# A change to a kernel

A Trainium2 kernel in raw Bass. Each change is traced through the code before it is run; then its result is given, and at the end why.

## The inputs

From the reference program:

~~~python
D_MODEL = 1024
BATCH = 1
SEQ = 256
DEPTH = 2
GRID_W = 64
CTX_LEN = 256
HEAD_DIM = 64
A_HEADS = 6
A_KV_HEADS = 2
A_GROUP = A_HEADS // A_KV_HEADS
WINDOW = 128
B_HEADS = 4
B_NOPE = 64
B_ROPE = 32
B_V = 64
B_Q_LORA = 256
B_KV_LORA = 128
C_HEADS = 6
C_KV_HEADS = 2
C_GROUP = C_HEADS // C_KV_HEADS
Q_BLOCK = 128
N_EXPERTS = 16
EXPERT_FF = 1024
CAPACITY_FACTOR = 2
N_BRANCHES = 3
ROPE_THETA = 10000.0
LN_EPS = 1e-5
RMS_EPS = 1e-6
ALPHA = (2 * DEPTH) ** 0.25
BETA = (8 * DEPTH) ** -0.25
A_SCALE = HEAD_DIM ** -0.5
B_SCALE = (B_NOPE + B_ROPE) ** -0.5
C_SCALE = HEAD_DIM ** -0.5
A_Q_W = A_HEADS * HEAD_DIM
A_KV_W = A_KV_HEADS * HEAD_DIM
C_Q_W = C_HEADS * HEAD_DIM
C_KV_W = C_KV_HEADS * HEAD_DIM
B_O_W = B_HEADS * B_V
IN_SIZES = (A_Q_W, A_KV_W, A_KV_W, B_Q_LORA, B_KV_LORA, B_ROPE, C_Q_W, C_KV_W, C_KV_W, N_BRANCHES * D_MODEL)
IN_W = sum(IN_SIZES)
BRANCH_W = A_Q_W + B_O_W + C_Q_W
kernel_name = "hybrid_diffusion_prefix_trunk"
def setup_inputs(seed: int = 0) -> dict:
    key = jax.random.key(seed)
    ks = jax.random.split(key, 24)
    nrm = lambda k, shape, scale: jax.random.normal(k, shape, jnp.float32) * scale
    gain = lambda k, shape: 1.0 + 0.02 * jax.random.normal(k, shape, jnp.float32)
    L = DEPTH
    return {
        "x": nrm(ks[0], (BATCH, SEQ, D_MODEL), 1.0),
        "c": nrm(ks[1], (BATCH, D_MODEL), 1.0),
        "ctx": nrm(ks[2], (BATCH, CTX_LEN, D_MODEL), 1.0),
        "c_ctx": nrm(ks[3], (D_MODEL,), 1.0),
        "w_ada": nrm(ks[4], (L, D_MODEL, 6 * D_MODEL), 0.5 * D_MODEL ** -0.5),
        "b_ada": nrm(ks[5], (L, 6 * D_MODEL), 0.01),
        "w_in": nrm(ks[6], (L, D_MODEL, IN_W), D_MODEL ** -0.5),
        "a_sink": nrm(ks[7], (L, A_HEADS), 0.5),
        "b_q_norm": gain(ks[8], (L, B_Q_LORA)),
        "b_kv_norm": gain(ks[9], (L, B_KV_LORA)),
        "b_w_uq": nrm(ks[10], (L, B_Q_LORA, B_HEADS * (B_NOPE + B_ROPE)), B_Q_LORA ** -0.5),
        "b_w_ukv": nrm(ks[11], (L, B_KV_LORA, B_HEADS * (B_NOPE + B_V)), B_KV_LORA ** -0.5),
        "c_q_norm": gain(ks[12], (L, HEAD_DIM)),
        "c_k_norm": gain(ks[13], (L, HEAD_DIM)),
        "w_branch": nrm(ks[14], (L, BRANCH_W, D_MODEL), A_Q_W ** -0.5),
        "w_out": nrm(ks[15], (L, D_MODEL, D_MODEL), BETA * D_MODEL ** -0.5),
        "ln1_g": gain(ks[16], (L, D_MODEL)),
        "ln1_b": nrm(ks[17], (L, D_MODEL), 0.01),
        "w_router": nrm(ks[18], (L, D_MODEL, N_EXPERTS), D_MODEL ** -0.5),
        "w_gate": nrm(ks[19], (L, N_EXPERTS, D_MODEL, EXPERT_FF), D_MODEL ** -0.5),
        "w_up": nrm(ks[20], (L, N_EXPERTS, D_MODEL, EXPERT_FF), D_MODEL ** -0.5),
        "w_down": nrm(ks[21], (L, N_EXPERTS, EXPERT_FF, D_MODEL), BETA * EXPERT_FF ** -0.5),
        "ln2_g": gain(ks[22], (L, D_MODEL)),
        "ln2_b": nrm(ks[23], (L, D_MODEL), 0.01),
    }
def setup_inputs(seed=0):
    import zlib
    import numpy as np
    out = dict(_drawn_inputs(seed))
    spreads = {}
    factors = {'ctx': 6.727,
     'c_ctx': 2.87,
     'b_ada': 8.0,
     'a_sink': 64.0,
     'b_q_norm': 8.0,
     'b_kv_norm': 8.0,
     'b_w_uq': 8.0,
     'b_w_ukv': 3.611,
     'c_q_norm': 8.0,
     'c_k_norm': 8.0,
     'ln1_b': 3.912,
     'ln2_b': 4.062}
    for name, (base, spread) in spreads.items():
        noise = np.random.default_rng([zlib.crc32(name.encode()), seed]).standard_normal(out[name].shape)
        drawn = base * np.exp(spread * noise) if base else spread * noise
        out[name] = __import__('jax').numpy.asarray(drawn.astype(out[name].dtype))
    for name, factor in factors.items():
        out[name] = (out[name] * factor).astype(out[name].dtype)
    return out
~~~

## The kernel

This version passes the check below. Parts that the changes do not touch are left out, as marked.

~~~python
import concourse.bass as bass
# ... lines 2 to 7 stand in the diff
P = 128
D = 1024
KT = D // P
DEPTH = 2
HD = 64
HEADS_A, HEADS_B = 6, 4
QK_B, ROPE_B = 96, 32
EXPERTS, CAP = 16, 32
ALPHA = (2 * DEPTH) ** 0.25
SCALE_AC, SCALE_B = HD ** -0.5, QK_B ** -0.5
LN_EPS, RMS_EPS = 1e-5, 1e-6
RING, SLOT = 8, 2048
ADA_BANK, TURN_BANK = 7, 6
GATE_COL = 1696
CHUNKS = {0: [(0, 512)], 1: [(512, 512)], 2: [(1056, 512)], 3: [(1024, 32), (1568, 128)]}
BRANCH_TILES = [(0, 3), (3, 5), (5, 8)]
SH1, SC1, G1, SH2, SC2, G2 = range(6)
C_ID, C_MASK, C_ROPE, C_IOTA, C_ALL = 0, 128, 640, 1024, 1056
# ... lines 26 to 28 left out
             ("P", 2, 0), ("TA", 3), ("P", 2, 1), ("TC", 0), ("P", 2, 2), ("TC", 1), ("P", 2, 3), ("TC", 2),
             ("TC", 3)]
PAIRS = [("A", 0), ("A", 2), ("A", 4), ("B", 0), ("B", 2), ("C", 0), ("C", 2), ("C", 4)]
def trunk(nc, x, c, ctx_in, c_ctx, w_ada, b_ada, w_in, a_sink, b_q_norm, b_kv_norm, b_w_uq, b_w_ukv, c_q_norm,
          c_k_norm, w_branch, w_out, ln1_g, ln1_b, w_router, w_gate, w_up, w_down, ln2_g, ln2_b, consts, out):
    es = ExitStack()
    with es:
        def sb(name, shape):
# ... lines 37 to 54 stand in the diff
        wr = sb("wr", [P, KT, EXPERTS])
        sink = sb("sink", [P, HEADS_A])
        nsink = sb("nsink", [P, HEADS_A])
        eps = sb("eps", [P, 2])
        krr = sb("krr", [P, 4, ROPE_B])
        small = sb("small", [P, 96])
        stats = sb("stats", [P, 2, 6])
        affn = sb("affn", [P, 2, 32])
        posn = sb("posn", [P, 2, 32])
        max8 = sb("max8", [32, 8])
        psum = es.enter_context(nc.psum_tensor("psum", [P, 8, 512], F32))
        mod_all = nc.dram_tensor("mod_all", (DEPTH, 2, 48, P), F32).ap()
        def part(t, at, *shape):
            n = 1
            for s in shape:
                n *= s
            v = t[:, at:at + n]
            if len(shape) == 2:
                v = v.rearrange("p (a b) -> p a b", b=shape[1])
            if len(shape) == 3:
                v = v.rearrange("p (a b c) -> p a b c", b=shape[1], c=shape[2])
            return v
        ident = cst[:, C_ID:C_ID + P]
        iota1 = cst[:, C_IOTA:C_IOTA + CAP]
        qT = {"A": part(A, 0, 6, 512), "C": part(A, 3072, 6, 512), "B": part(A, 6144, 4, 512)}
        kT = {"A": part(A, 8192, 512), "C": part(A, 8704, 512), "B": part(A, 9216, 4, 512)}
        V = {"A": part(A, 11264, 4, P), "C": part(A, 11776, 4, P), "B": part(A, 12288, 4, 256)}
        merged = part(A, 0, 4, D)
        mT = part(A, 4096, KT, 512)
        xsT = part(A, 0, KT, 1024)
        sil = part(A, 8192, 2, 512)
        hid = part(A, 9216, 2, 512)
        hidT = part(A, 10240, 2, 512)
        ysb = part(A, 11264, 2, 512)
        qpad = part(B, 0, 2, 768)
        knat = part(B, 1536, 2, P)
        cqn = part(B, 1792, 2, 384)
        qbn = part(B, 2560, 2, 384)
        kbn = part(B, 3328, 2, 384)
        oT = part(B, 0, KT, 512)
        YG = part(B, 0, 4, D)
        uq = part(PR, 0, 2, 384)
        ukv = part(PR, 768, 512)
# ... lines 98 to 103 stand in the diff
        m1, m2, sq, xg = (part(W, 512 * i, 512) for i in range(4))
# ... lines 105 to 112 stand in the diff
        topT = part(W, 3072, 4, 256)
        ohw = part(hT[:, :, :].rearrange("p a b -> p (a b)"), 0, 4, 512)
        ohT = part(hT[:, :, :].rearrange("p a b -> p (a b)"), 2048, 8, 256)
        bank_filled = [sem(f"bank_filled{b}") for b in range(8)]
        bank_drained = [sem(f"bank_drained{b}") for b in range(8)]
        slot_filled = [sem(f"slot_filled{s}") for s in range(RING)]
        slot_free = [sem(f"slot_free{s}") for s in range(RING)]
        consts_in = sem("consts_in")
        c_in = sem("c_in")
        zeros_set = sem("zeros_set")
        x_in = sem("x_in")
        proj_par_in = sem("proj_par_in")
        norm_par_in = sem("norm_par_in")
        router_in = sem("router_in")
        sink_in = sem("sink_in")
        bias_in = sem("bias_in")
        mod_stored = sem("mod_stored")
# ... lines 130 to 135 stand in the diff
        cqn_ready = sem("cqn_ready")
        qkb_ready = sem("qkb_ready")
        qk_ready = sem("qk_ready")
        pads_zero = sem("pads_zero")
        max_ready = sem("max_ready")
        prob_ready = sem("prob_ready")
        gate_used = sem("gate_used")
        merged_ready = sem("merged_ready")
# ... lines 144 to 155 left out
        y_used = sem("y_used")
        out_stored = sem("out_stored")
        dve_step = sem("dve_step")
        act_step = sem("act_step")
        pool_step = sem("pool_step")
        block = es.enter_context(nc.Block())
        groups = {}
# ... lines 163 to 169 stand in the diff
            return b
        def drained(eng, key):
            b, _, n = groups[key]
            eng.wait_ge(bank_drained[b], n)
        def second(eng, key):
            b, _, n = groups[key]
            eng.wait_ge(bank_drained[b], n - 1)
            return b
        def streams(l):
            return [0, 1] if l < DEPTH - 1 else [1]
        def tiles(l):
# ... lines 181 to 186 stand in the diff
            return 32 * (2 * l + s) if l == 0 else 64
        ADA_LATER = [(0, 1), (0, 2), (1, 0), (1, 1), (1, 2)]
        QKV_TURNS = 16
        ada_due = {}
        for n in range(8 * len(ADA_LATER)):
            at = n if n < QKV_TURNS else QKV_TURNS + (n - QKV_TURNS) * 11 // 4
            which = ADA_LATER[n // 8]
            ada_due.setdefault(at, {})["products"] = which + (n % 8,)
            if n % 8 == 7:
                ada_due.setdefault(at, {})["move"] = which
                ada_due.setdefault(at + 2, {})["turn"] = which
                if which[1] == 2:
                    ada_due.setdefault(at + 4, {})["rows"] = which[0]
        @block.tensor
        def _(pe):
            def begin(key, takers=1, bank=None):
                b = turn[0] % 6 if bank is None else bank
                if bank is None:
                    turn[0] += 1
                if drains[b]:
                    pe.wait_ge(bank_drained[b], drains[b])
                fills[b] += 1
                drains[b] += takers
                groups[key] = (b, fills[b], drains[b])
                return b
            def end(ins, b):
# ... lines 213 to 224 stand in the diff
                    ins.then_inc(slot_free[n % RING], 1)
                    event = (slot_free[n % RING], frees[n % RING])
                freed[n] = event
            def mm(o, a, b, start=True, stop=True):
                return nc.tensor.matmul(o, a, b, start=start, stop=stop, skip_group_check=True)
            def ada_products(l, third, k):
                if k == 0:
                    begin(("ada", l, third), bank=ADA_BANK)
                n, w = piece(w_ada[l, k * P:(k + 1) * P, third * 2048:(third + 1) * 2048], 2048)
                for g in range(4):
                    ins = mm(psum[32 * g:32 * g + 32, ADA_BANK, :], cs[:, k, :], w[:, 512 * g:512 * g + 512],
                             k == 0, k == KT - 1)
                if k == KT - 1:
                    free(n, event=end(ins, ADA_BANK))
                else:
                    free(n, ins)
            def ada_turn(l, third):
                drained(pe, ("ada", l, third))
                b = begin(("adaT", l, third), bank=TURN_BANK)
                for j in range(4):
                    ins = nc.tensor.transpose(psum[:, b, P * j:P * j + P], modrow[:, P * j:P * j + P], ident)
                end(ins, b)
            def ada_rows(l):
                pe.wait_ge(mod_cols, 3 * l + 3)
                b = begin(("adaR", l), bank=TURN_BANK)
                end(nc.tensor.transpose(psum[0:96, b, 0:P], modcol[:, l, :, :].rearrange("p s c -> p (s c)"), ident), b)
# ... lines 251 to 266 left out
            def qkv(l):
                held, turns = None, 0
                for step in QKV_STEPS:
                    kind, t = step[0], step[-1]
                    cut = l == DEPTH - 1 and t < 2
                    if kind == "P":
# ... lines 273 to 278 left out
                        lo = 384 if cut and ch in (0, 2) else 0
                        if ch == 1:
                            drained(pe, ("hT", l, t, 0))
                            drained(pe, ("hT", l, t, 1))
# ... lines 283 to 285 left out
                        event = end(ins, b)
# ... lines 287 to 295 left out
                    if kind == "U":
                        drained(pe, ("N", l, t))
# ... lines 298 to 321 left out
            def attention(l, s, step):
                nk = 2 if s == 0 else 4
                us = units(l, s)
                for i in range(len(us) + 5):
                    if i < len(us):
                        u, j, h, q = us[i]
                        br, head = PAIRS[j][0], PAIRS[j][1] + h
                        t = 2 * s + q
                        b = begin(("S", l, s, u))
                        if br == "B":
                            mm_in = qT["B"][0:QK_B, head, t * P:(t + 1) * P], kT["B"][0:QK_B, head, 0:nk * P]
                        else:
                            mm_in = qT[br][:, head, t * P:(t + 1) * P], kT[br][:, 0:nk * P]
                        if i == 0:
                            for tt in range(4):
                                drained(pe, ("TBk", l, tt))
                                drained(pe, ("TAr", l, tt))
                                drained(pe, ("TCr", l, tt))
                                if not (l == DEPTH - 1 and tt < 2):
                                    for name in ("TBq", "TAq", "TCq"):
                                        drained(pe, (name, l, tt))
                        end(mm(psum[:, b, 0:nk * P], *mm_in), b)
# ... lines 344 to 350 left out
                    if i >= 5 and us[i - 5][0] % 4 == 3:
                        u, j, _, _ = us[i - 5]
                        for v in range(u - 3, u + 1):
                            drained(pe, ("T", l, s, v))
                        b = begin(("O", l, s, j))
                        br, h0 = PAIRS[j]
                        for k in range(nk):
                            for h in (0, 1):
                                col = HD * (h0 + h if br == "B" else (h0 + h) // 3)
                                p = pT[:, (2 * j + h) % 3, :].rearrange("p (k q) -> p k q", q=256)
                                ins = mm(psum[HD * h:HD * h + HD, b, 0:256], V[br][:, k, col:col + HD], p[:, k, :],
# ... lines 362 to 390 stand in the diff
                for i in range(len(ts) + 3):
                    if i < len(ts):
                        t = ts[i]
                        pe.wait_ge(merged_ready, first_tile(l) + i + 1)
                        for j in (0, 1):
                            transposes(("M", l, t, j),
                                       [merged[:, t, k * P:(k + 1) * P] for k in range(4 * j, 4 * j + 4)])
                    if 1 <= i <= len(ts):
                        t = ts[i - 1]
                        if wo is None:
                            wo = [piece([w_out[l, 512 * h:512 * h + 512, 512 * n:512 * n + 512]], 4, 512)
                                  for n in (0, 1) for h in (0, 1)]
                        drained(pe, ("M", l, t, 0))
                        drained(pe, ("M", l, t, 1))
                        for n in (0, 1):
                            b = begin(("Y", l, t, n))
                            for k in range(KT):
                                ins = mm(psum[:, b, :], mT[:, k, t * P:(t + 1) * P], wo[2 * n + k // 4][1][:, k % 4, :],
                                         k == 0, k == KT - 1)
                            event = end(ins, b)
                        if i == len(ts):
                            for m, _ in wo:
                                free(m, event=event)
                    if 2 <= i <= len(ts) + 1:
                        pe.wait_ge(x_ready, 2 * first_tile(l) + i - 1)
                        x_transposes("h2T", l, ts[i - 2])
                    if i >= 3:
                        t = ts[i - 3]
                        drained(pe, ("h2T", l, t, 0))
                        drained(pe, ("h2T", l, t, 1))
# ... lines 421 to 435 left out
            def choose(l):
# ... lines 437 to 445 left out
                pe.wait_ge(onehot_ready, first_tile(l) + len(tiles(l)))
                gather(l, 0)
                pe.wait_ge(weighted_ready, first_tile(l) + len(tiles(l)))
                for t in tiles(l):
                    transposes(("OT", l, t), [ohw[:, t, g * P:(g + 1) * P] for g in range(4)])
            def experts(l):
                M = CAP * len(streams(l))
                G = P // M
                Wd = D // G
                def into(e):
                    bg = begin(("HG", l, e))
                    bu = begin(("HU", l, e))
                    if e in (0, 8):
                        for k in range(KT):
                            for s in streams(l):
                                drained(pe, ("XS", l, k, s, e // 8))
# ... lines 462 to 475 left out
                def down(e):
                    drained(pe, ("HT", l, e))
# ... lines 478 to 490 left out
                def scatter(g):
                    if g == 0:
                        for t in tiles(l):
                            drained(pe, ("OT", l, t))
# ... lines 495 to 516 left out
            b = begin("c", bank=ADA_BANK)
            end(nc.tensor.transpose(psum[:, b, 0:2 * KT], cin[:, :], ident[0:2 * KT, 0:2 * KT]), b)
            pe.wait_ge(bias_in, 32)
            b = begin("bias", bank=TURN_BANK)
            end(nc.tensor.transpose(psum[:, b, 0:48 * DEPTH], bias_rows[:, :], ident[0:48 * DEPTH, 0:48 * DEPTH]), b)
            for k in range(KT):
# ... lines 523 to 525 left out
            for l in range(DEPTH):
                for t in range(4):
# ... lines 528 to 530 left out
                    else:
                        pe.wait_ge(x_ready, 2 * first_tile(l - 1) + len(tiles(l - 1)) + t + 1)
                    x_transposes("hT", l, t)
                qkv(l)
                for s in streams(l):
                    step = attention(l, s, step)
                gates(l)
                project_and_route(l)
                choose(l)
# ... lines 540 to 546 stand in the diff
                    sp.dma_start(dst, src).then_inc(slot_filled[n % RING], 16)
                    continue
                if len(src) == 1:
                    sp.dma_start(dst, src[0].rearrange("(k p) n -> p k n", p=P)).then_inc(slot_filled[n % RING], 16)
                    continue
                at = 0
                for i, s in enumerate(src):
                    w = s.shape[1]
                    ins = sp.dma_start(dst[:, :, at:at + w], s.rearrange("(k p) n -> p k n", p=P))
# ... lines 556 to 559 left out
                    else:
                        ins.then_inc(slot_filled[n % RING], 16)
                    at += w
            sp.wait_ge(x_ready, 2 * first_tile(DEPTH))
            sp.dma_start(out.rearrange("b (t p) d -> p (b t) d", p=P), X[:, 2:4, :]).then_inc(out_stored, 16)
            sp.wait_ge(out_stored, 16)
        @block.gpsimd
        def _(pool):
# ... lines 568 to 570 left out
            pool.dma_start(X[:, 0:2, :], ctx_in.rearrange("b (t p) d -> p (b t) d", p=P)).then_inc(x_in, 16)
            pool.dma_start(X[:, 2:4, :], x.rearrange("b (t p) d -> p (b t) d", p=P)).then_inc(x_in, 16)
            def store_rows(l):
                drained(pool, ("adaR", l))
# ... lines 575 to 577 left out
            def norm_par(l, second):
# ... lines 579 to 587 left out
                at = 0
# ... lines 589 to 595 left out
            for l in range(DEPTH):
# ... lines 597 to 605 left out
                pool.dma_start(part(PR, 1664, HD), row(c_q_norm[l, :])).then_inc(proj_par_in, 16)
                pool.dma_start(part(PR, 1728, HD), row(c_k_norm[l, :])).then_inc(proj_par_in, 16)
# ... lines 608 to 614 left out
                pool.wait_ge(mod_stored, 16 * DEPTH)
                norm_par(l, False)
                pool.wait_ge(x_ready, 2 * first_tile(l) + len(tiles(l)))
                norm_par(l, True)
                M = CAP * len(streams(l))
                Wd = D * M // P
                for e in range(EXPERTS):
# ... lines 622 to 627 left out
                    for n in range(P // M):
                        for i, s in enumerate(streams(l)):
                            at = n * M + i * CAP
# ... lines 631 to 634 left out
        def _(act):
            act.dma_start(cin[0:KT, :], c_ctx.rearrange("(k p) -> k p", p=P)).then_inc(c_in, 16)
            act.dma_start(cin[KT:2 * KT, :], c[0, :].rearrange("(k p) -> k p", p=P)).then_inc(c_in, 16)
# ... lines 638 to 642 left out
            def run(ins):
                steps[0] += 1
                ins.then_inc(act_step, 1)
# ... lines 646 to 651 left out
            def ada_move(l, third):
# ... lines 653 to 655 left out
                nc.scalar.copy(modrow[:, :], psum[:, b, :]).then_inc(bank_drained[b], 1)
            def ada_hook(step):
# ... lines 658 to 660 left out
                if "rows" in due:
# ... lines 662 to 664 left out
                    nc.scalar.copy(mod_rows[:, :], psum[0:96, b, 0:P]).then_inc(bank_drained[b], 1)
# ... lines 666 to 675 left out
            def qkv(l):
                turns = 0
                for step in QKV_STEPS:
                    kind, t = step[0], step[-1]
                    cut = l == DEPTH - 1 and t < 2
                    cols = slice(t * P, (t + 1) * P)
# ... lines 682 to 701 left out
                    if kind == "P" and step[1] == 3:
                        b = filled(act, ("P", l, 3, t))
                        nc.scalar.copy(V["C"][:, t, :], psum[:, b, 32:160]).then_inc(bank_drained[b], 1)
                    if kind == "P" and step[1] == 2:
                        b = filled(act, ("P", l, 2, t))
                        lo = 384 if cut else 0
# ... lines 708 to 727 left out
                    if kind in ("TA", "TC"):
                        if not cut:
# ... lines 730 to 735 left out
                            nc.scalar.copy(kT[kind[1]][:, cols], psum[:, b, 256:384]).then_inc(bank_drained[b], 1)
                        else:
                            b = filled(act, (kind + "r", l, t))
                            nc.scalar.copy(kT[kind[1]][:, cols], psum[:, b, 0:P]).then_inc(bank_drained[b], 1)
            def attention(l, s, step):
                nk = 2 if s == 0 else 4
                us = units(l, s)
                for i in range(len(us) + 5):
                    if i < len(us):
                        u, j, h, q = us[i]
                        br, head = PAIRS[j][0], PAIRS[j][1] + h
# ... lines 747 to 760 left out
                    if 3 <= i < len(us) + 3:
# ... lines 762 to 764 left out
                        if hd >= 3:
                            filled(act, ("O", l, s, (hd - 3) // 2))
                        p = pT[:, hd % 3, :].rearrange("p (k q) -> p k q", q=256)
                        nc.scalar.copy(p[:, 0:nk, q * P:(q + 1) * P],
                                       psum[:, b, 0:nk * P].rearrange("p (k q) -> p k q", k=nk)) \
                            .then_inc(bank_drained[b], 1)
                    if i >= 5 and us[i - 5][0] % 4 == 3:
                        j = us[i - 5][1]
                        b = filled(act, ("O", l, s, j))
                        nc.scalar.copy(oT[:, j, 256 * s:256 * s + 256], psum[:, b, 0:256]) \
# ... lines 775 to 782 left out
            for l in range(DEPTH):
                n_gates = 6 * first_tile(l)
                for t in range(4):
                    if t == 0:
                        act.wait_ge(mod_cols, 1 if l == 0 else 6)
                    modulated("hT", l, t, SC1, SH1)
                qkv(l)
                if l == 0:
# ... lines 791 to 806 stand in the diff
                        for j in (0, 1):
                            b = filled(act, ("M", l, ts[i], j))
                            nc.scalar.copy(mT[:, 4 * j:4 * j + 4, ts[i] * P:(ts[i] + 1) * P],
                                           psum[:, b, :].rearrange("p (k q) -> p k q", k=4)) \
                                .then_inc(bank_drained[b], 1)
                    if 2 <= i <= len(ts) + 1:
                        if i == 2:
                            act.wait_ge(mod_cols, 3 * (l + 1))
                        modulated("h2T", l, ts[i - 2], SC2, SH2)
                    if i >= 3:
                        t = ts[i - 3]
                        col = 16 * (t // 2 - streams(l)[0])
# ... lines 819 to 823 left out
                    if 1 <= i <= len(ts):
                        norm_root(2 * first_tile(l) + i)
                M = CAP * len(streams(l))
                def gathered(half):
                    for k in range(KT):
                        for i, s in enumerate(streams(l)):
                            b = filled(act, ("XS", l, k, s, half))
                            dst = xsT[:, k, 8 * half * M:8 * half * M + 8 * M] \
                                .rearrange("p (e m) -> p e m", m=M)[:, :, CAP * i:CAP * i + CAP]
                            nc.scalar.activation(dst, psum[:, b, 0:256].rearrange("p (e m) -> p e m", m=CAP),
# ... lines 834 to 842 left out
                for e in range(EXPERTS):
# ... lines 844 to 852 left out
                    nc.scalar.copy(hidT[:, e % 2, 0:Wd], psum[:, b, 0:Wd]).then_inc(bank_drained[b], 1)
# ... lines 854 to 856 left out
        def _(dve):
            steps = [0]
            V_ = nc.vector
            def run(ins):
                steps[0] += 1
                ins.then_inc(dve_step, 1)
                dve.wait_ge(dve_step, steps[0])
            def mark(sem):
                V_.engine_nop().then_inc(sem, 1)
            def ada_columns(l, third):
                b = filled(dve, ("adaT", l, third))
                src = psum[:, b, :].rearrange("p (j g r) -> p g j r", j=4, g=4)
                bias = bias_cols[:, 48 * l + 16 * third:48 * l + 16 * third + 16].rearrange("p (g j) -> p g j", g=4)
                dst = modcol[:, l, :, 16 * third:16 * third + 16]
                for s in (0, 1):
                    ins = V_.tensor_tensor(dst[:, s, :].rearrange("p (g j) -> p g j", g=4), src[:, :, :, s], bias,
                                           ALU.add)
                run(ins)
                mark(bank_drained[b])
                if third != 1:
                    at = 8 if third == 0 else 0
# ... lines 878 to 892 left out
            def rope(t, xin, outs, h, half):
                at = C_ROPE + 192 * (t - 2) + (0 if half == 16 else 128)
# ... lines 895 to 903 left out
                for z in (0, 1):
                    ins = V_.tensor_tensor(o5[:, :, :, z, :], x5[:, :, :, 1 - z, :],
# ... lines 906 to 920 left out
            def qkv(l):
                turns = 0
                for step in QKV_STEPS:
# ... lines 924 to 930 left out
                    if kind == "P" and step[1] == 1:
# ... lines 932 to 940 left out
                        V_.scalar_tensor_tensor(cqn[:, i, 0:256], psum[:, b, 128:384], small[:, 20:21],
                                                gain_cq[:, 0:256], ALU.mult, ALU.mult).then_inc(rms_taken, 1)
                        V_.scalar_tensor_tensor(cqn[:, i, 256:384], psum[:, b, 384:512], small[:, 21:22],
                                                gain_cq[:, 256:384], ALU.mult, ALU.mult).then_inc(cqn_ready, 1)
                        mark(bank_drained[b])
                    if kind == "P" and step[1] == 3:
# ... lines 947 to 949 left out
                        else:
                            rope(t, psum[:, b, 0:ROPE_B], [(krr[:, t, :], lambda v: v[:, 0:ROPE_B])], 1, 8)
                            mark(bank_drained[b])
                    if kind == "U":
# ... lines 954 to 957 left out
                        if not cut:
                            b = filled(dve, ("UQ", l, t))
                            src = psum[:, b, 0:384].rearrange("p (h d) -> p h d", h=4)
                            if t < 2:
                                V_.tensor_copy(qb, src).then_inc(bank_drained[b], 1)
                            else:
# ... lines 964 to 967 left out
                                mark(bank_drained[b])
# ... lines 969 to 972 left out
                        drained(dve, ("P", l, 3, t))
                        V_.tensor_copy(kb[:, :, HD:], krr[:, t, :].unsqueeze(1).to_broadcast([P, 4, ROPE_B])) \
                            .then_inc(qkb_ready, 1)
                    if kind == "P" and step[1] == 0:
# ... lines 977 to 986 left out
                        mark(bank_drained[b])
                        mark(qk_ready)
                    if kind == "P" and step[1] == 2:
# ... lines 990 to 1001 left out
                        mark(bank_drained[b])
# ... lines 1003 to 1020 left out
            def attention(l, s, step):
                nk = 2 if s == 0 else 4
                us = units(l, s)
                for i in range(len(us) + 5):
                    if i < len(us):
                        u, j, h, q = us[i]
                        br, head = PAIRS[j][0], PAIRS[j][1] + h
# ... lines 1028 to 1033 left out
                        if br == "A":
                            V_.tensor_scalar(small[:, c4:c4 + 1], small[:, c4 + 3:c4 + 4], SCALE_AC,
                                             nsink[:, head:head + 1], ALU.mult, ALU.min).then_inc(max_ready, 1)
# ... lines 1037 to 1043 left out
                    if 1 <= i < len(us) + 1:
                        u, j, h, q = us[i - 1]
                        c4 = 64 + 4 * (u % 4)
                        drained(dve, ("S", l, s, u))
# ... lines 1048 to 1051 left out
                        V_.tensor_scalar(prob[:, u % 4, 0:nk * P], prob[:, u % 4, 0:nk * P],
                                         small[:, c4 + 2:c4 + 3], None, ALU.mult).then_inc(prob_ready, 1)
# ... lines 1054 to 1065 left out
            def project(l, i):
# ... lines 1067 to 1070 left out
                    for n in (0, 1):
                        b = filled(dve, ("Y", l, t, n))
                        ins = V_.tensor_tensor(lt[:, 512 * n:512 * n + 512], psum[:, b, :],
                                               gate_of[t // 2][:, 512 * n:512 * n + 512], ALU.mult)
                        ins.then_inc(bank_drained[b], 1)
                    drained(dve, ("Y", l, t, 1))
                    run(V_.scalar_tensor_tensor(lt, X[:, t, :], ALPHA, lt, ALU.mult, ALU.add))
                    layer_norm(l, t, 2 * first_tile(l) + i, lt)
            def affinity(l, i):
# ... lines 1080 to 1083 left out
                drained(dve, ("R", l, t))
# ... lines 1085 to 1087 left out
            def route(l):
# ... lines 1089 to 1099 left out
                mark(bank_drained[b])
# ... lines 1101 to 1105 left out
                V_.tensor_tensor(topT[0:R, 3, :], topT[0:R, 3, :], topT[0:R, 2, :], ALU.mult).then_inc(pos_ready, 1)
                b = filled(dve, ("PT", l))
                run(V_.tensor_copy(posn[:, :, 0:R], psum[:, b, 0:2 * R].rearrange("p (i r) -> p i r", i=2)))
                mark(bank_drained[b])
# ... lines 1110 to 1115 left out
                dve.wait_ge(onehot_ready, first_tile(l) + len(tiles(l)))
                for t in tiles(l):
                    col = 16 * (t // 2 - S0)
                    V_.tensor_tensor(ohw[:, t, :].rearrange("p (e m) -> p e m", m=CAP),
                                     onehot[:, t, :].rearrange("p (e m) -> p e m", m=CAP),
                                     affn[:, t % 2, col:col + 16].unsqueeze(2).to_broadcast([P, EXPERTS, CAP]),
                                     ALU.mult).then_inc(weighted_ready, 1)
            def experts(l):
                M = CAP * len(streams(l))
                Wd = D * M // P
                dve.wait_ge(norm_par_in, 160 * l + 160)
                def scatter(g):
                    for i, t in enumerate(tiles(l)):
                        for n in (0, 1):
                            b = filled(dve, ("SC", l, g, t, n))
                            cols = slice(512 * n, 512 * n + 512)
                            V_.tensor_tensor(X[:, t, cols], X[:, t, cols], psum[:, b, :], ALU.add) \
                                .then_inc(bank_drained[b], 1)
                        drained(dve, ("SC", l, g, t, 1))
                        if g == 3:
                            layer_norm(l, t, 2 * first_tile(l) + len(tiles(l)) + i, X[:, t, :])
                for e in range(EXPERTS + 1):
                    if e < EXPERTS:
                        b = filled(dve, ("HU", l, e))
                        drained(dve, ("HG", l, e))
# ... lines 1141 to 1144 left out
                        mark(bank_drained[b])
                    if e == 4:
                        for s in streams(l):
                            filled(dve, ("XS", l, KT - 1, s, 1))
                        for t in tiles(l):
                            run(V_.tensor_scalar(X[:, t, :], X[:, t, :], ALPHA, None, ALU.mult))
                    if e >= 5 and e % 4 == 1:
                        scatter(e // 4 - 1)
                    if e >= 1:
# ... lines 1154 to 1156 left out
                        V_.tensor_tensor(ysb[:, (e - 1) % 2, 0:Wd], psum[:, b, 0:Wd], gate_y[:, 0:Wd], ALU.mult) \
                            .then_inc(y_ready, 1)
                        mark(bank_drained[b])
# ... lines 1160 to 1162 left out
            V_.tensor_copy(bias_cols[:, :], psum[:, b, 0:48 * DEPTH]).then_inc(bank_drained[b], 1)
            drained(dve, "bias")
            ada_columns(0, 0)
            step = QKV_TURNS
            for l in range(DEPTH):
                dve.wait_ge(sink_in, 16 * (l + 1))
                run(V_.tensor_scalar(nsink[:, :], sink[:, :], -1.0, None, ALU.mult))
                for t in range(4):
                    modulated(l, t)
                qkv(l)
                if l == 0:
                    ada_hook(QKV_TURNS - 1)
# ... lines 1175 to 1197 stand in the diff
        "c_q_norm", "c_k_norm", "w_branch", "w_out", "ln1_g", "ln1_b", "w_router", "w_gate", "w_up", "w_down",
        "ln2_g", "ln2_b"]
def tables():
    import numpy as np
    grid_w, window = 64, 128
    t = np.zeros((P, C_ALL), np.float32)
    t[:, C_ID:C_ID + P] = np.eye(P)
    for q in (0, 1):
        pos = q * P + np.arange(P)
        far = np.abs(pos[:, None] - np.arange(256)[None, :]) > window
        t[:, C_MASK + 256 * q:C_MASK + 256 * q + 256] = np.where(far, -1e30, 0.0)
        at = C_ROPE + 192 * q
        for half in (16, 8):
            freqs = (np.float32(10000.0) ** (-np.arange(half, dtype=np.float32) / half)).astype(np.float32)
            for axis, p in enumerate((pos // grid_w, pos % grid_w)):
                ang = p.astype(np.float32)[:, None] * freqs
                a = at + 2 * half * axis
                t[:, a:a + 2 * half] = np.concatenate([np.cos(ang), np.cos(ang)], 1)
                t[:, a + 4 * half:a + 6 * half] = np.concatenate([-np.sin(ang), np.sin(ang)], 1)
            at += 8 * half
    t[:, C_IOTA:C_IOTA + CAP] = 1 + np.arange(CAP)
    return t
def kernel(**inputs):
# ... lines 1221 to 1225 left out
    for name in _INS:
        a = np.ascontiguousarray(inputs[name])
        arrays[f"in_{name}"] = a
        args.append(nc.dram_tensor(f"in_{name}", a.shape, F32, kind="ExternalInput").ap())
    arrays["in_tables"] = tables()
    args.append(nc.dram_tensor("in_tables", (P, C_ALL), F32, kind="ExternalInput").ap())
# ... lines 1232 to 1235 left out
~~~

## The check

Each version is built for the chip and then run in the instruction-level simulator with its race detector on. The run must end, and the outputs must be finite and agree with the reference within bounds. A version can fail by a data race, a semaphore race, a deadlock, NaN or inf, wrong values, a read of memory that it has not written, or a refusal by the build. The simulator fills memory that was never written with NaN and refuses most reads of bytes that still belong to an earlier tile.

## Change 1, to the kernel above

~~~diff
--- before.py
+++ after.py
@@ -2,6 +2,7 @@
 from concourse import mybir
 from contextlib import ExitStack
 F32 = mybir.dt.float32
+F32R = mybir.dt.float32r
 ALU = mybir.AluOpType
 ACT = mybir.ActivationFunctionType
 AX = mybir.AxisListType.X
@@ -37,18 +38,30 @@
             return es.enter_context(nc.sbuf_tensor(name, shape, F32))
         def sem(name):
             return es.enter_context(nc.semaphore(name))
-        ring = sb("ring", [P, RING, SLOT])
-        X = sb("X", [P, 4, D])
-        hT = sb("hT", [P, KT, 512])
-        A = sb("A", [P, 13312])
-        B = sb("B", [P, 4096])
-        PR = sb("PR", [P, 4096])
-        W = sb("W", [P, 4096])
+        arena = nc.sbuf_base + (-nc.sbuf_base) % 64
+        sizes = {"ring": RING * SLOT, "X": 4 * D, "hT": KT * 512, "A": 13312, "B": 4096, "PR": 4096, "W": 4096}
+        sb("arena", [P, sum(sizes.values()) + 16])
+        place, at = {}, arena
+        for name, n in sizes.items():
+            place[name] = at
+            at += 4 * n
+        def fixed(name, shape, dtype=F32, where=None, skip=0):
+            return nc.alloc_sbuf_tensor_at(name, shape, dtype, offset=place[where or name] + 4 * skip)
+        ring = fixed("ring", [P, RING, SLOT])
+        X = fixed("X", [P, 4, D])
+        hT = fixed("hT", [P, KT, 512])
+        A = fixed("A", [P, 13312])
+        B = fixed("B", [P, 4096])
+        PR = fixed("PR", [P, 4096])
+        W = fixed("W", [P, 4096])
+        ring_r = fixed("ring_r", [P, RING, SLOT], F32R, "ring")
+        h_hi = fixed("h_hi", [P, KT, 512], F32R, "A", 4096)
+        h_lo = fixed("h_lo", [P, KT, 512], F32R, "hT")
+        o_hi = fixed("o_hi", [P, KT, 512], F32R, "A", 8192)
+        o_lo = fixed("o_lo", [P, KT, 512], F32R, "B")
         cst = sb("cst", [P, C_ALL])
         cs = sb("cs", [P, KT, 32])
-        cin = sb("cin", [2 * KT, P])
         modrow = sb("modrow", [P, 512])
-        bias_rows = sb("bias_rows", [48 * DEPTH, P])
         bias_cols = sb("bias_cols", [P, 48 * DEPTH])
         modcol = sb("modcol", [P, DEPTH, 2, 48])
         mod_rows = sb("mod_rows", [96, P])
@@ -98,6 +111,7 @@
         gain_cq = part(PR, 1280, 384)
         gain_q = part(PR, 1664, HD)
         gain_k = part(PR, 1728, HD)
+        bias_rows, cin = part(PR, 3584, P)[0:48 * DEPTH, :], part(PR, 3712, P)[0:2 * KT, :]
         norm_g, norm_b = part(PR, 0, D), part(PR, D, D)
         gate_of = {0: part(PR, 2048, D), 1: part(PR, 3072, D)}
         gate_y = part(PR, 2048, 512)
@@ -105,8 +119,8 @@
         cqT = part(W, 2048, 3, 512)
         prob = part(PR, 0, 4, 512)
         pT = part(W, 0, 3, 1024)
-        sg = part(W, 0, 2, 512)
-        gtmp = part(W, 1024, 512)
+        sg = part(W, 0, 4, 512)
+        gtmp = part(W, 2048, 512)
         ln_t = part(W, 0, 2, D)
         onehot = part(W, 0, 4, 512)
         ones = part(W, 2560, 256)
@@ -130,6 +144,8 @@
         mod_cols = sem("mod_cols")
         part_in = sem("part_in")
         parts = [0]
+        split_high = sem("split_high")
+        split_low = sem("split_low")
         root_ready = sem("root_ready")
         sumsq_ready = sem("sumsq_ready")
         rms_taken = sem("rms_taken")
@@ -163,7 +179,8 @@
         fills, drains = [0] * 8, [0] * 8
         turn = [0]
         pieces, freed = [], []
-        frees = [0] * RING
+        frees, loads = [0] * RING, [0] * RING
+        splits = [[] for _ in range(DEPTH)]
         def filled(eng, key):
             b, n, _ = groups[key]
             eng.wait_ge(bank_filled[b], n)
@@ -181,6 +198,21 @@
             return [t for s in streams(l) for t in (2 * s, 2 * s + 1)]
         def first_tile(l):
             return sum(len(tiles(i)) for i in range(l))
+        def first_splits(l):
+            return 2 * len(tiles(l)) + 3
+        def split_base(l):
+            return sum(first_splits(i) + 15 for i in range(l))
+        def split_order(l):
+            f = first_splits(l)
+            out = []
+            for s in range(6):
+                before = list(range(f)) if s == 0 else []
+                after = []
+                if s < 5:
+                    before += [f + 3 * s, f + 3 * s + 1]
+                    after = [f + 3 * s + 2]
+                out.append((before, after))
+            return out
         def units(l, s):
             return [(4 * j + 2 * h + q, j, h, q) for j in range(8) for h in (0, 1) for q in (0, 1)]
         def unit_base(l, s):
@@ -213,12 +245,27 @@
                 ins.then_inc(bank_filled[b], 1)
                 return (bank_filled[b], fills[b])
             def piece(src, *shape):
+                n = load(src, *shape)
+                pe.wait_ge(slot_filled[n % RING], 16 * loads[n % RING])
+                return n, pieces[n][0]
+            def load(src, *shape):
                 n = len(pieces)
-                dst = part(ring[:, n % RING, :], 0, *shape)
-                pieces.append((dst, src))
+                pieces.append((part(ring[:, n % RING, :], 0, *shape), src))
                 freed.append(None)
-                pe.wait_ge(slot_filled[n % RING], 16 * (n // RING + 1))
-                return n, dst
+                loads[n % RING] += 1
+                return n
+            def split_piece(l, src, *shape):
+                n = load(src, *shape)
+                pieces.append(None)
+                freed.append(None)
+                hi, lo = (part(ring_r[:, m % RING, :], 0, *shape) for m in (n + 1, n))
+                splits[l].append((pieces[n][0], hi, lo, hi.bitcast(F32),
+                                  (n, 16 * loads[n % RING])))
+                return len(splits[l]), n, hi, lo
+            def split_rows(l, src, hi, lo, t):
+                cols = slice(t * P, (t + 1) * P)
+                splits[l].append((src[:, :, cols], hi[:, :, cols], lo[:, :, cols], hi[:, :, cols].bitcast(F32), None))
+                return len(splits[l])
             def free(n, ins=None, event=None):
                 if event is None:
                     frees[n % RING] += 1
@@ -362,29 +409,69 @@
                                          k == 0, k == nk - 1)
                         end(ins, b)
                 return step
+            def mm3(o, a_hi, a_lo, b_hi, b_lo, first, last):
+                mm(o, a_hi, b_hi, first, False)
+                mm(o, a_hi, b_lo, False, False)
+                return mm(o, a_lo, b_hi, False, last)
             def gates(l):
-                for n in (0, 1):
-                    for br, (lo, hi) in enumerate(BRANCH_TILES):
-                        at = GATE_COL + br * D + n * 512
-                        wg = [piece([w_in[l, 512 * h:512 * h + 512, at:at + 512]], 4, 512) for h in (0, 1)]
-                        wb = piece([w_branch[l, lo * P:hi * P, n * 512:n * 512 + 512]], hi - lo, 512)
-                        for t in tiles(l):
-                            b = begin(("G", l, n, br, t))
-                            for k in range(KT):
-                                ins = mm(psum[:, b, :], hT[:, k, t * P:(t + 1) * P], wg[k // 4][1][:, k % 4, :], k == 0,
-                                         k == KT - 1)
-                            end(ins, b)
-                            if n == 0 and br == 0 and t == tiles(l)[0]:
-                                for s in streams(l):
-                                    for j in range(8):
-                                        drained(pe, ("O", l, s, j))
-                            b = begin(("BR", l, n, br, t))
-                            for k in range(lo, hi):
-                                ins = mm(psum[:, b, :], oT[:, k, t * P:(t + 1) * P], wb[1][:, k - lo, :], k == lo,
-                                         k == hi - 1)
-                            event = end(ins, b)
-                        for m, _ in wg + [wb]:
-                            free(m, event=event)
+                ts = tiles(l)
+                base = split_base(l)
+                h_split, o_split = {}, {}
+                ready = [0]
+                def need(number):
+                    if number > ready[0]:
+                        ready[0] = number
+                        pe.wait_ge(split_low, base + number)
+                sets = [(n, br) for n in (0, 1) for br in range(3)]
+                def gate_pieces(n, br):
+                    at = GATE_COL + br * D + n * 512
+                    return [split_piece(l, [w_in[l, 512 * h:512 * h + 512, at:at + 512]], 4, 512) for h in (0, 1)]
+                for n, br in sets:
+                    lo_k, hi_k = BRANCH_TILES[br]
+                    if (n, br) == (0, 0):
+                        h_split[ts[0]] = split_rows(l, hT, h_hi, h_lo, ts[0])
+                        at = GATE_COL
+                        wg = [split_piece(l, [w_in[l, 0:512, at:at + 512]], 4, 512)]
+                        for t in ts[1:]:
+                            h_split[t] = split_rows(l, hT, h_hi, h_lo, t)
+                        wg.append(split_piece(l, [w_in[l, 512:1024, at:at + 512]], 4, 512))
+                    else:
+                        wg = gate_pieces(n, br)
+                    wb = split_piece(l, [w_branch[l, lo_k * P:hi_k * P, n * 512:n * 512 + 512]], hi_k - lo_k, 512)
+                    if (n, br) == (0, 0):
+                        for t in ts:
+                            o_split[t] = split_rows(l, oT, o_hi, o_lo, t)
+                    banks = {}
+                    for h in (0, 1):
+                        number, m, w_hi, w_lo = wg[h]
+                        for t in ts:
+                            cols = slice(t * P, (t + 1) * P)
+                            if h == 0:
+                                banks[t] = (begin(("G", l, n, br, t)), )
+                            need(number)
+                            need(h_split[t])
+                            b = banks[t][0]
+                            for k in range(4 * h, 4 * h + 4):
+                                ins = mm3(psum[:, b, :], h_hi[:, k, cols], h_lo[:, k, cols], w_hi[:, k % 4, :],
+                                          w_lo[:, k % 4, :], k == 0, k == KT - 1)
+                            if h == 1:
+                                event = end(ins, b)
+                        if h == 0:
+                            free(m, ins)
+                            freed[m + 1] = freed[m]
+                        else:
+                            freed[m] = freed[m + 1] = event
+                    number, m, w_hi, w_lo = wb
+                    for t in ts:
+                        cols = slice(t * P, (t + 1) * P)
+                        b = begin(("BR", l, n, br, t))
+                        need(number)
+                        need(o_split[t])
+                        for k in range(lo_k, hi_k):
+                            ins = mm3(psum[:, b, :], o_hi[:, k, cols], o_lo[:, k, cols], w_hi[:, k - lo_k, :],
+                                      w_lo[:, k - lo_k, :], k == lo_k, k == hi_k - 1)
+                        event = end(ins, b)
+                    freed[m] = freed[m + 1] = event
             def project_and_route(l):
                 ts = tiles(l)
                 wo = None
@@ -540,7 +627,10 @@
                 experts(l)
         @block.sync
         def _(sp):
-            for n, (dst, src) in enumerate(pieces):
+            for n, what in enumerate(pieces):
+                if what is None:
+                    continue
+                dst, src = what
                 if n >= RING:
                     sp.wait_ge(*freed[n - RING])
                 if not isinstance(src, list):
@@ -791,16 +881,28 @@
                     ada_hook(QKV_TURNS - 1)
                 for s in streams(l):
                     step = attention(l, s, step)
-                for n in (0, 1):
-                    for br in range(3):
-                        for t in tiles(l):
-                            b = filled(act, ("G", l, n, br, t))
-                            i = n_gates
-                            n_gates += 1
-                            if i >= 2:
-                                act.wait_ge(gate_used, i - 1)
-                            nc.scalar.activation(sg[:, i % 2, :], psum[:, b, :], ACT.Sigmoid) \
-                                .then_inc(bank_drained[b], 1)
+                drained(act, ("O", l, 1, 7))
+                def high(i):
+                    src, hi, _, _, where = splits[l][i]
+                    if where:
+                        m, count = where
+                        act.wait_ge(slot_filled[m % RING], count)
+                        if m + 1 >= RING:
+                            act.wait_ge(*freed[m + 1 - RING])
+                    nc.scalar.copy(hi, src).then_inc(split_high, 1)
+                for (before, after), (n, br) in zip(split_order(l), [(n, br) for n in (0, 1) for br in range(3)]):
+                    for i in before:
+                        high(i)
+                    for t in tiles(l):
+                        b = filled(act, ("G", l, n, br, t))
+                        i = n_gates
+                        n_gates += 1
+                        if i >= 4:
+                            act.wait_ge(gate_used, i - 3)
+                        nc.scalar.activation(sg[:, i % 4, :], psum[:, b, :], ACT.Sigmoid) \
+                            .then_inc(bank_drained[b], 1)
+                    for i in after:
+                        high(i)
                 ts = tiles(l)
                 for i in range(len(ts) + 3):
                     if i < len(ts):
@@ -1175,23 +1277,29 @@
                 for s in streams(l):
                     step = attention(l, s, step)
                 n_gates = 6 * first_tile(l)
-                for n in (0, 1):
-                    for br in range(3):
-                        for t in tiles(l):
-                            b = filled(dve, ("BR", l, n, br, t))
-                            drained(dve, ("G", l, n, br, t))
-                            i = n_gates
-                            n_gates += 1
-                            dst = merged[:, t, 512 * n:512 * n + 512]
-                            V_.tensor_tensor(dst if br == 0 else gtmp, sg[:, i % 2, :], psum[:, b, :], ALU.mult) \
-                                .then_inc(gate_used, 1)
-                            mark(bank_drained[b])
-                            if br:
-                                dve.wait_ge(gate_used, i + 1)
-                                ins = V_.tensor_tensor(dst, dst, gtmp, ALU.add)
-                                run(ins)
-                                if br == 2 and n == 1:
-                                    mark(merged_ready)
+                def low(i):
+                    src, _, lo, hi_read, _ = splits[l][i]
+                    dve.wait_ge(split_high, split_base(l) + i + 1)
+                    V_.tensor_tensor(lo, src, hi_read, ALU.subtract).then_inc(split_low, 1)
+                for (before, after), (n, br) in zip(split_order(l), [(n, br) for n in (0, 1) for br in range(3)]):
+                    for i in before:
+                        low(i)
+                    for t in tiles(l):
+                        b = filled(dve, ("BR", l, n, br, t))
+                        drained(dve, ("G", l, n, br, t))
+                        i = n_gates
+                        n_gates += 1
+                        dst = merged[:, t, 512 * n:512 * n + 512]
+                        V_.tensor_tensor(dst if br == 0 else gtmp, sg[:, i % 4, :], psum[:, b, :], ALU.mult) \
+                            .then_inc(gate_used, 1)
+                        mark(bank_drained[b])
+                        if br:
+                            dve.wait_ge(gate_used, i + 1)
+                            run(V_.tensor_tensor(dst, dst, gtmp, ALU.add))
+                            if br == 2 and n == 1:
+                                mark(merged_ready)
+                    for i in after:
+                        low(i)
                 route(l)
                 experts(l)
 _INS = ["x", "c", "ctx", "c_ctx", "w_ada", "b_ada", "w_in", "a_sink", "b_q_norm", "b_kv_norm", "b_w_uq", "b_w_ukv",
~~~

### Trace

1. The diff, hunk by hunk.
   - `F32R` is added.
   - The seven big buffers move to fixed offsets over one reserved `arena`. Aliases appear: `ring_r` on ring, `h_hi` on A at 4096, `h_lo` on hT, `o_hi` on A at 8192, `o_lo` on B.
   - `cin` and `bias_rows` move into PR at 3712 and 3584.
   - `sg` grows to 4 slots (W 0..2047); `gtmp` moves to W 2048..2559.
   - Semaphores `split_high` and `split_low` are added, with `loads`, `splits` and the order helpers.
   - `piece` is divided into `load` plus a wait; `split_piece` takes two ring slots.
   - `gates` on PE uses `mm3`, holds its G banks over two halves, and loses the `drained(pe, ("O", ...))` loop.
   - SP skips `None` pieces.
   - ACT gains `high`, and the sigmoid slot becomes `i % 4`.
   - DVE gains `low`.

2. Space. The arena holds 16384+4096+4096+13312+4096+4096+4096 = 50176 floats, 200704 B, plus 64. The other SBUF tensors: cst 1056, cs 256, modrow 512, bias_cols 96, modcol 192, mod_rows 128, wr 128, sink and nsink 12, eps 2, krr 128, small 96, stats 12, affn 64, posn 64, max8 8 = 2754 floats, 11016 B. The sum is 211784 B before any padding. The Trainium skill's SBUF page gives about 208 KiB usable, 212992 B. The old layout also held `cin` and `bias_rows`, 1024 B, so the new one is 960 B smaller. Rounding the base up to 64 shifts the views by at most 63 B, which the 64 spare bytes cover.

3. Are `cin` and `bias_rows` overwritten in PR before PE transposes them? Their bytes are floats 3584..3839. `prob` ends at 2048 and the projection parameters at 1792. Only `gate_of[1]` (3072..4095) overlaps, filled through `norm_par` after `pool.wait_ge(mod_stored, 16 * DEPTH)`. That follows both `adaR` drains, and PE issues those transposes long after the two startup transposes. The DMA writers keep `c_in` and `bias_in`. Closed.

4. What lies under the new views when ACT writes them?
   - `h_hi` covers A 4096..8191, part of qT C and qT B.
   - `o_hi` covers A 8192..12287, which is kT A, C, B and V A, C. V B starts at 12288.
   - ACT first runs `drained(act, ("O", l, 1, 7))`. That drain is an ACT copy made after `filled` for the last O group.
   - The skill's TensorE page says matmuls start and complete in program order, so every S and O read of qT, kT and V has ended.
   - `merged` (0..4095) overlaps neither view. `mT` overlaps `h_hi`, but is filled after M transposes that follow every gate matmul on PE.

5. Does the single drain cover all eight `oT` copies that `high` reads? They were made by ACT itself, which is a strict FIFO, and the awaited copy is the last. The DVE subtraction and PE come later through `split_high` and `split_low`. The removed PE waits on O therefore have a replacement: PE reads only `o_hi` and `o_lo`, after `need(o_split[t])`.

6. Do the counts match the order? For l = 0, `f` = 2·4+3 = 11. PE appends h0, wg0, h1, h2, h3, wg1, wb, o0..o3: eleven entries, indices 0..10. Each later set appends wg0, wg1, wb.
   - `split_order` gives 0..10, 11, 12 before set 0's tiles and 13 after; then 14, 15 / 16; set 4 gives 23, 24 / 25; set 5 none.
   - The order is monotonic, 26 in all, and `split_base(1)` = 26. For l = 1, f = 7 and the total is 22.
   - ACT alone increments `split_high` and DVE alone `split_low`, each in index order. DVE waits base+i+1; PE waits base+number, with number one-based. Each wait names one definite increment.

7. Ring slots. Let set 0 begin at piece n0: wg0 n0 (high part n0+1), wg1 n0+2, wb n0+4; set 1 wg0 n0+6, wg1 n0+8, wb n0+10. SP loads n0+8 only after `freed[n0]`. For the high slot n0+9 no DMA runs, and ACT waits `freed[n0+1]`, set equal to `freed[n0]`. The h == 1 and wb paths also set both entries. `slot_filled` is compared with 16 times `loads` for that slot, so a slot skipped by DMA does not disturb the count. The next DMA over a high slot waits on that slot's freed event.

8. Can ACT block on freed slots while PE needs ACT? Set 0: index 12 needs `freed[n0+1]`, the end of PE's h == 0 matmuls, which need only indices 0, 1, 2, 3, 4. Those are issued earlier. PE takes four G banks and needs no sigmoid until its third BR bank; ACT reaches the sigmoids after index 12.
   - After set 0's tiles, index 13 needs `freed[n0+3]`, the last G end, already awaited by the sigmoid.
   - Set 1: index 14 waits for wb of set 0 to finish. Index 15 waits for set 1's h == 0, whose weights are 11 and 12, both done, and whose banks were drained by set 0's sigmoids and DVE products. DVE makes those products before `low(13)`.
   - Set 4 repeats this pattern with set 5's pieces, and set 5 adds no splits. The four `wo` loads wait for set 4 wb and set 5 wg0. No cycle appears.

9. In-place low parts. `low` computes `lo = src - hi_read` over `src`. It waits for ACT's copy of the same index, so ACT's read has ended; ACT also awaited the DMA. For hT rows, all QKV reads ended before the last O fill. The access is elementwise at identical addresses and `tensor_tensor` has no 2-port mode, so overlap is harmless.

10. Sums. For G, `first` is true only at k = 0 in the first product and `last` only at k = 7 of the second half. Each tile has its own bank, so the start flag of one cannot clear another's bits. BR begins at `lo_k` and ends at `hi_k - 1`. The three products omit only lo·lo. Both operands of every `mm3` product are F32R, were written as F32R by ACT or DVE, and the output is 512 fp32, one bank.

11. `sg` and `gtmp`. Gate i waits `gate_used >= i - 3`, so gate i-4, the slot's last reader, is done. At i = 4 it waits for 1; at i = 23 for 20. `gtmp` at 2048..2559 clears `sg` and ends where `ones` begins. `pT` lies below both, but PE's reads precede G and BR fills. The add still waits `gate_used >= i + 1`, and `run` finishes it before `gtmp` is rewritten.

12. Forecast. No fault is established. The riskiest access is ACT writing a high part into ring slot m+1, which SP no longer guards; `act.wait_ge(*freed[m + 1 - RING])` closes it. The remaining doubt is how the builder treats overlapping fixed allocations and the F32R bitcast; the Trainium skill does not say. The version should pass.

Verdict before the run: it passes the check (chance of passing: 83 in 100).

### Result

The version passed the check.

## Why change 1 passed

A near version read memory that it had not written, or went out of bounds:

~~~text
RuntimeError: Attempt to read data for sbuf tensor A_52 (id: 10) accessed memory that's potentially conflicting with
  - h_hi_57 (line 49, 
~~~

From that version to this one:

~~~diff
--- before.py
+++ after.py
@@ -203,5 +203,4 @@
         def split_base(l):
             return sum(first_splits(i) + 15 for i in range(l))
-        h_hi_read, o_hi_read = part(A, 4096, KT, 512), part(A, 8192, KT, 512)
         def split_order(l):
             f = first_splits(l)
@@ -261,10 +260,10 @@
                 freed.append(None)
                 hi, lo = (part(ring_r[:, m % RING, :], 0, *shape) for m in (n + 1, n))
-                splits[l].append((pieces[n][0], hi, lo, part(ring[:, (n + 1) % RING, :], 0, *shape),
+                splits[l].append((pieces[n][0], hi, lo, hi.bitcast(F32),
                                   (n, 16 * loads[n % RING])))
                 return len(splits[l]), n, hi, lo
-            def split_rows(l, src, hi, hi_read, lo, t):
+            def split_rows(l, src, hi, lo, t):
                 cols = slice(t * P, (t + 1) * P)
-                splits[l].append((src[:, :, cols], hi[:, :, cols], lo[:, :, cols], hi_read[:, :, cols], None))
+                splits[l].append((src[:, :, cols], hi[:, :, cols], lo[:, :, cols], hi[:, :, cols].bitcast(F32), None))
                 return len(splits[l])
             def free(n, ins=None, event=None):
@@ -431,9 +430,9 @@
                     lo_k, hi_k = BRANCH_TILES[br]
                     if (n, br) == (0, 0):
-                        h_split[ts[0]] = split_rows(l, hT, h_hi, h_hi_read, h_lo, ts[0])
+                        h_split[ts[0]] = split_rows(l, hT, h_hi, h_lo, ts[0])
                         at = GATE_COL
                         wg = [split_piece(l, [w_in[l, 0:512, at:at + 512]], 4, 512)]
                         for t in ts[1:]:
-                            h_split[t] = split_rows(l, hT, h_hi, h_hi_read, h_lo, t)
+                            h_split[t] = split_rows(l, hT, h_hi, h_lo, t)
                         wg.append(split_piece(l, [w_in[l, 512:1024, at:at + 512]], 4, 512))
                     else:
@@ -442,5 +441,5 @@
                     if (n, br) == (0, 0):
                         for t in ts:
-                            o_split[t] = split_rows(l, oT, o_hi, o_hi_read, o_lo, t)
+                            o_split[t] = split_rows(l, oT, o_hi, o_lo, t)
                     banks = {}
                     for h in (0, 1):
~~~

The easiest break is ownership by tensor name. `h_hi` is its own tensor laid over `A` at 4096. ACT fills it with `nc.scalar.copy(hi, src)`, and DVE must then read that high part as fp32 to form `lo`.

The near version read it through `h_hi_read`, which is `part(A, 4096, KT, 512)`. Its run stopped at a read "for sbuf tensor A_52" on memory "potentially conflicting with" `h_hi_57`. The likely reader is DVE's `V_.tensor_tensor(lo, src, hi_read, ALU.subtract)` at index 0, since the first split is an `hT` row. The rule comes from the message and the check's text: the simulator refuses most reads under one tensor of bytes last written under another, even at the same address.

`hi[:, :, cols].bitcast(F32)` and `hi.bitcast(F32)` keep the tensor and change only the dtype, so writer and reader share one name. The same edit covers `o_hi` over `A` and the ring slots. Those near-version reads were not run past the first error.

Other alias reads keep their names. `src` is read as `hT`, `B` or `ring` before `lo` replaces those bytes, and PE's `mm3` products read only `h_hi`, `h_lo`, `o_hi`, `o_lo` and `ring_r` views. Order rests on `dve.wait_ge(split_high, split_base(l) + i + 1)`.

On a chip. No chip run of this version is shown, and a pass in the simulator leaves that open.

The trace in hindsight. The forecast was right, but no step tested the name under which `hi_read` reads; step 12 left "the F32R bitcast" as an open doubt. Steps 4, 6, 7 and 9 close the order of writes.

Step 5 is false in "all eight `oT` copies": layer 0 has two streams of eight pairs, so sixteen copies; eight holds for layer 1 only. The drain still follows the last one.

Step 8 is false in "set 1's h == 0, whose weights are 11 and 12": h == 0 needs only split 11, and 12 is the h == 1 half. No wait changes.

The pass settles that the overlapping fixed tensors and the bitcast are accepted, and that the 211784 B in step 2 fit. Steps 3 and 4 partly rest on left-out lines.

To carry over. When a change lays a second tensor over existing bytes, check for each read that it goes through the tensor that last wrote those bytes, with a bitcast of that same tensor where another dtype is needed.
